# A change to a kernel

A Trainium2 kernel in Tile. Each change is traced through the code before it is run; then its result is given, and at the end why.

## The inputs

From the reference program:

~~~python
D_MODEL = 1024
BATCH = 1
SEQ = 512
DEPTH = 1
DEC_BATCH = 8
DEC_SEQ = 1
PAST_LEN = 4096
PAGE_SIZE = 128
MIX_WIDTH = D_MODEL
N_HEADS = 8
QK_NOPE = 64
QK_ROPE = 32
V_DIM = 64
MLA_WIDTH = N_HEADS * V_DIM
Q_RANK = D_MODEL // 4
KV_RANK = D_MODEL // 8
CHUNK = 128
N_CG = 8
CG_WIDTH = MIX_WIDTH - MLA_WIDTH
CG_DIM = CG_WIDTH // N_CG
D_FF = 2816
CONV_W = 3
PLE_DIM = 256
ROPE_THETA = 10000.0
EPS = 1e-6
Q_BLOCK = 128
SCALE = (QK_NOPE + QK_ROPE) ** -0.5
OFF_KV = Q_RANK
OFF_KR = Q_RANK + KV_RANK
OFF_U = OFF_KR + QK_ROPE
OFF_V = OFF_U + CG_WIDTH
IN_WIDTH = OFF_V + CG_WIDTH
kernel_name = 'hybrid_mla_chunkmlp_convffn_ple_step'
~~~

The reference program's inputs, by name, type and shape:

~~~text
x_prompt: float32 [1, 512, 1024]
x_sample: float32 [8, 1, 1024]
cache_ckv: float32 [1, 320, 128, 128]
cache_krope: float32 [1, 320, 128, 32]
state_conv: float32 [1, 8, 2, 5632]
page_table: int32 [8, 32]
p_prompt: float32 [1, 1, 512, 256]
p_sample: float32 [1, 8, 1, 256]
attn_norm_w: float32 [1, 1024]
w_in: float32 [1, 1024, 1440]
q_norm_w: float32 [1, 256]
w_uq: float32 [1, 256, 768]
q_nope_norm_w: float32 [1, 64]
q_rope_norm_w: float32 [1, 32]
kv_norm_w: float32 [1, 128]
k_rope_norm_w: float32 [1, 32]
w_uk: float32 [1, 128, 8, 64]
k_nope_norm_w: float32 [1, 64]
w_uv: float32 [1, 128, 8, 64]
w_s: float32 [1, 8, 128, 128]
b_s: float32 [1, 8, 128]
w_o: float32 [1, 1024, 1024]
ffn_norm_w: float32 [1, 1024]
w_ff_in: float32 [1, 1024, 5632]
conv_w: float32 [1, 3, 5632]
conv_b: float32 [1, 5632]
w_ff_out: float32 [1, 2816, 1024]
ple_norm_w: float32 [1, 1024]
w_ple_gate: float32 [1, 1024, 1024]
w_ple_proj: float32 [1, 256, 1024]
ple_post_norm_w: float32 [1, 1024]
~~~

## The kernel

This version passes the check below. Parts that the changes do not touch are left out, as marked.

~~~python
from contextlib import ExitStack
import concourse.bass as bass
import concourse.tile as tile
from concourse import mybir, bass_isa
from concourse._compat import with_exitstack
F32 = mybir.dt.float32
F32R = mybir.dt.float32r
BF16 = mybir.dt.bfloat16
I32 = mybir.dt.int32
U32 = mybir.dt.uint32
AF = mybir.ActivationFunctionType
ALU = mybir.AluOpType
AX = mybir.AxisListType
PSUM = bass.MemoryType.PSUM
D = 1024
T = 512
B = 8
NT = T + B
HT = NT // 2
H = 8
DN = 64
DR = 32
DQ = DN + DR
R = 128
NPG = 32
NPOOL = 320
PAGE = 128
CGW = 512
NFF = 22
SCALE = float(DQ) ** -0.5
EPS = 1e-6
NCONST = 1381
NEG = -1.0e30
NU = 20
NW = 9
NWR = 3
NG = 10
NAT = 8
@with_exitstack
def trunk_step(ctx: ExitStack, tc: tile.TileContext, I, O):
    nc = tc.nc
    cp = ctx.enter_context(tc.tile_pool(name="cp", bufs=1))
    up = ctx.enter_context(tc.tile_pool(name="up", bufs=1))
    pmm = ctx.enter_context(tc.tile_pool(name="pmm", bufs=3, space=PSUM))
    pms = ctx.enter_context(tc.tile_pool(name="pms", bufs=2, space=PSUM))
    uid = [0]
    def nm(s):
        uid[0] += 1
        return f"{s}_{uid[0]}"
    def U(dt=F32):
        return up.tile([128, 1040], dt, tag="U", name=nm("u"), bufs=NU)
    def W(dt=F32):
        return up.tile([128, 1024], dt, tag="W", name=nm("w"), bufs=NW)
    def WR(dt=F32):
        return up.tile([128, 1024], dt, tag="WR", name=nm("wr"), bufs=NWR)
    def G(dt=F32):
        return up.tile([128, 520], dt, tag="G", name=nm("g"), bufs=NG)
    def A(dt=F32):
        return up.tile([128, 520], dt, tag="A", name=nm("a"), bufs=NAT)
    def Q():
        return up.tile([128, 512], F32, tag="sq", name=nm("sq"), bufs=3)
    def S(w=16, dt=F32):
        return up.tile([128, w], dt, tag=f"s{w}", name=nm("s"), bufs=10 if w == 16 else 1)
    def const(shape, dt, name):
        return cp.tile(shape, dt, tag=name, name=name)
    def mm():
        return pmm.tile([128, 2, 512], F32, tag="mm", name=nm("mm"))
    def ms():
        return pms.tile([128, 512], F32, tag="ms", name=nm("ms"))
    def u3(t, a, b):
        return t[:, 0:a * b].rearrange("p (a b) -> p a b", a=a)
    def pair(n, dt=F32):
        return [u3(U(dt), 2, NT) for _ in range(n)]
    g_at = const([128, 8], F32, "g_at")
    nc.sync.dma_start(g_at, I["g_at"])
    cst = const([128, NCONST], F32, "cst")
    off = [0]
    def take(n):
        off[0] += n
        return cst[:, off[0] - n:off[0]]
# ... lines 81 to 84 left out
    rope_t = take(320).rearrange("p (t f) -> p t f", t=5)
    ident = take(128)
    trilT = take(128)
    maskf = take(128)
    cw = take(176).rearrange("p (m k) -> p m k", k=4)
    row8 = take(272)
    sel = take(8)
    gqk8 = row8[:8, 0:128].rearrange("p (a d) -> p a d", a=2)
    ws8 = row8[:8, 128:144].rearrange("p (a d) -> p a d", a=2)
    eye8 = row8[:8, 144:272].rearrange("p (a d) -> p a d", a=2)
    ones = const([128, 128], F32, "ones")
    nc.vector.memset(ones, 1.0)
    c3 = const([128, 3], F32, "c3")
    for i, n in enumerate((256, 128, 32)):
        nc.vector.memset(c3[:, i:i + 1], 1.0 / n)
    def sub(dl, src, dh, eng="v"):
        return (nc.vector if eng == "v" else nc.gpsimd).tensor_sub(dl, src, dh.bitcast(F32))
    def split(dh, dl, src, scale=None, h="a", l="v"):
        if h == "a":
            if scale is None:
                nc.scalar.copy(dh, src)
            else:
                nc.scalar.activation(dh, src, AF.Copy, scale=scale)
        else:
            nc.vector.tensor_copy(dh, src)
        if scale is None:
            sub(dl, src, dh, l)
        else:
            nc.vector.scalar_tensor_tensor(dl, src, scale, dh.bitcast(F32), op0=ALU.mult, op1=ALU.subtract)
    def mm3(out, lh, ll, rh, rl, start, stop):
        nc.tensor.matmul(out, lh, rh, start=start, stop=False)
        nc.tensor.matmul(out, lh, rl, start=False, stop=False)
        return nc.tensor.matmul(out, ll, rh, start=False, stop=stop)
    def newton(out, var, y0, t):
        nc.vector.scalar_tensor_tensor(t, var, -0.5, t, op0=ALU.mult, op1=ALU.mult)
        nc.vector.scalar_tensor_tensor(out, t, 1.5, y0, op0=ALU.add, op1=ALU.mult)
    def rsqrt_big(out, var, y0, t):
        nc.scalar.activation(y0, var, AF.Ln)
        nc.scalar.activation(y0, y0, AF.Exp, scale=-0.5)
        nc.scalar.activation(t, y0, AF.Square)
        newton(out, var, y0, t)
    def rsqrt_small(out, var, y, t):
        nc.vector.tensor_scalar(y.bitcast(I32), var.bitcast(I32), 1, None, op0=ALU.arith_shift_right)
        nc.vector.tensor_scalar(y.bitcast(I32), y.bitcast(I32), -1.0, float(0x5F3759DF), op0=ALU.mult, op1=ALU.add)
        for i in range(3):
            nc.vector.tensor_mul(t, y, y)
            newton(out if i == 2 else y, var, y, t)
    wunits = []
    wraw = []
    wtiles = []
    def wq_add(src, w, l="v", scale=None, tile_=W, parts=1):
        cuts = [(i * w // parts, (i + 1) * w // parts) for i in range(parts)]
        wunits.append((src, l, scale or [None] * parts, tile_, cuts))
        return len(wunits) - 1
    def wload(i):
        while len(wraw) <= i:
            src, _, _, _, cuts = wunits[len(wraw)]
            wraw.append(WR())
            for a, b in cuts if len(wraw) == 1 else [(0, cuts[-1][1])]:
                nc.sync.dma_start(wraw[-1][:, a:b], src[:, a:b])
    def wget(i, ahead=3):
        while len(wtiles) < min(i + 1 + ahead, len(wunits)):
            n = len(wtiles)
            wload(n)
            _, l, scale, tile_, cuts = wunits[n]
            wh, wl = tile_(F32R), tile_(F32R)
            for (a, b), sc in zip(cuts, scale):
                split(wh[:, a:b], wl[:, a:b], wraw[n][:, a:b], scale=sc, l=l)
            wraw[n] = None
            wtiles.append((wh, wl))
        return wtiles[i]
    k_qkr = [wq_add(I["w_qkr"][j], 832, tile_=U, parts=1 if j else 2) for j in range(4)]
    k_uq = [wq_add(I["w_uq"][j], 768, scale=[g_q[:, i:i + 1] for i in range(2)], parts=2) for j in range(2)]
    k_u = [wq_add(I["w_u"][m], 1024, l="g") for m in range(4)]
    k_v = [wq_add(I["w_v"][j], 1024, l="g") for j in range(4)]
    class Norm:
        def __init__(self):
            self.acc = None
        def add(self, src):
            q = G()
            nc.scalar.activation(q, src, AF.Square)
            if self.acc is None:
                self.acc = q
            else:
                nc.vector.tensor_add(self.acc, self.acc, q)
        def finish(self, out):
            var, y0, t = G(), G(), G()
            for b in range(2):
                bs = slice(b * HT, (b + 1) * HT)
                ps = ms()
                nc.tensor.matmul(ps[:, 0:HT], ones, self.acc[:, bs], start=True, stop=True)
                nc.vector.tensor_scalar(var[:, bs], ps[:, 0:HT], 1.0 / D, EPS, op0=ALU.mult, op1=ALU.add)
            rsqrt_big(out, var, y0, t)
    nc.scalar.preload_act_table_set("natural_log_exp_and_others")
    TOK = [(0, 128), (128, 128), (256, 128), (384, 128), (512, 8)]
    ORD = (4, 0, 1, 2, 3)
    ps = ms()
    for i in range(7):
        nc.tensor.matmul(ps[:, 0:128], ones, ones, start=True, stop=True)
    xh, xl = [], []
    zps = [mm() for _ in range(3)]
    n0 = Norm()
    wz = []
    rstd_b = const([128, NT], F32, "rstd_b")
    rtok = const([128, 5], F32, "rtok")
    nc.gpsimd.memset(rtok, 1.0)
    def z_mm(t, j):
        t0, n = TOK[t]
        sl = slice(t0, t0 + n)
        wh, wl = wz[j]
        for i in range(2):
            mm3(zps[t // 2][:n, t % 2, 0:416], xh[j][:, i, sl], xl[j][:, i, sl], u3(wh, 2, 416)[:, i], u3(wl, 2, 416)[:, i],
                j == 0 and i == 0, j == 3 and i == 1)
    xr = []
    for j in range(4):
# ... lines 200 to 222 left out
    def u_mm(m):
        wh, wl = wget(k_u[m], 1)
        wh, wl = u3(wh, 8, 128), u3(wl, 8, 128)
        ps = mm()
        for kt in range(8):
            j, i = kt // 2, kt % 2
            for b in range(2):
                bs = slice(b * HT, (b + 1) * HT)
                mm3(ps[:, b, 0:HT], wh[:, kt], wl[:, kt], xh[j][:, i, bs], xl[j][:, i, bs], kt == 0, kt == 7)
        uT[m] = A()
        nc.vector.tensor_mul(u3(uT[m], 2, HT), ps[:, :, 0:HT], u3(rstd_b, 2, HT))
        nc.scalar.activation(uT[m], uT[m], AF.Gelu_apprx_tanh)
# ... lines 235 to 254 left out
    ps = ms()
    for t, (t0, n) in enumerate(TOK):
# ... lines 257 to 260 left out
    def t3(s):
        return s[:, 0:15].rearrange("p (t i) -> p t i", t=5)
# ... lines 263 to 273 left out
    ct_h, ct_l = (up.tile([128, NT], F32R, tag="P2", name=nm("ct"), bufs=2) for _ in range(2))
    def rope_tables(dst, g):
        nc.vector.tensor_mul(dst[:, :, 0:32], rope_t[:, :, 0:32], g.unsqueeze(1).to_broadcast([128, 5, 32]))
        nc.vector.tensor_mul(dst[:, :, 32:48], rope_t[:, :, 32:48], g[:, 16:32].unsqueeze(1).to_broadcast([128, 5, 16]))
        nc.vector.tensor_mul(dst[:, :, 48:64], rope_t[:, :, 48:64], g[:, 0:16].unsqueeze(1).to_broadcast([128, 5, 16]))
    def rope(dst, src, cos, sn, a, b, eng=nc.vector):
        eng.tensor_mul(a, src, cos)
        eng.tensor_mul(b[:, :, 0:16], src[:, :, 16:32], sn[:, :, 0:16])
        eng.tensor_mul(b[:, :, 16:32], src[:, :, 0:16], sn[:, :, 16:32])
        eng.tensor_add(dst, a, b)
# ... lines 284 to 288 left out
    for ts_, ssq in zip(((4, 0, 1), (2, 3)), sqs):
# ... lines 290 to 292 left out
        nc.vector.tensor_scalar(ssq[:, lo:hi], ssq[:, lo:hi], EPS, None, op0=ALU.add)
        rsqrt_small(comb[:, lo:hi], ssq[:, lo:hi], y0[:, lo:hi], tt[:, lo:hi])
        nc.vector.tensor_mul(t3(comb)[:, lo // 3:hi // 3], t3(comb)[:, lo // 3:hi // 3],
                             rtok[:, lo // 3:hi // 3].unsqueeze(2).to_broadcast([128, (hi - lo) // 3, 3]))
        for t in ts_:
            t0, n = TOK[t]
            k = t * 3
            z = zr[t]
            nc.vector.tensor_scalar(z[:, 0:256], z[:, 0:256], comb[:, k:k + 1], None, op0=ALU.mult)
            nc.vector.scalar_tensor_tensor(ctok[:, t], z[:, 256:384], comb[:, k + 1:k + 2], g_kv, op0=ALU.mult, op1=ALU.mult)
            nc.vector.tensor_scalar(kra[:, t * 32:t * 32 + 32], z[:, 384:416], comb[:, k + 2:k + 3], None, op0=ALU.mult)
            pt_ = ms()
            for i in range(2):
                nc.tensor.transpose(pt_[:, i * 128:i * 128 + n], z[:n, i * 128:(i + 1) * 128], ident[:n, :n])
            nc.tensor.transpose(pt_[:, 256:256 + n], ctok[:n, t], ident[:n, :n])
            q = G(F32R)
            qv = q[:, 0:512].rearrange("p (a i n) -> p a i n", a=2, i=2)[:, :, :, 0:n]
            split(qv[:, 0], qv[:, 1], pt_[:, 0:256].rearrange("p (i n) -> p i n", i=2)[:, :, 0:n])
            split(ct_h[:, t0:t0 + n], ct_l[:, t0:t0 + n], pt_[:, 256:256 + n])
            qlat[t] = q
    nc.gpsimd.tensor_copy(cnew, ctok[:8, 4])
# ... lines 314 to 316 left out
    for nme, src in (("ckv", ctok), ("krope", krt)):
        nc.sync.dma_start(O[nme][0:T].rearrange("(t p) f -> p t f", p=128), src[:, 0:4])
        nc.sync.dma_start(O[nme][T:NT], src[:8, 4])
    wuk32 = G()
    nc.sync.dma_start(wuk32[:, 0:512], I["w_uk"])
    wukq = []
    for s in range(2):
        th, tl = (up.tile([128, 2, 260], F32R, tag="P", name=nm("wuk"), bufs=4) for _ in range(2))
        split(th[:, :, 0:256], tl[:, :, 0:256], u3(wuk32, 2, 256))
        wukq.append((th, tl))
    wuq = [wget(k_uq[j], 0) for j in range(2)]
    def h96(t, n=128):
        return t[:n, 0:768].rearrange("p (h d) -> p h d", d=DQ)
    rt = G()
    rt_q = rt[:, 0:320].rearrange("p (t f) -> p t f", t=5)
    rope_tables(rt_q, g_qr)
    qtok, ktok = {}, {}
    stat, rsd = const([128, 5, 24], F32, "stat"), const([128, 5, 24], F32, "rsd")
    nc.gpsimd.memset(stat, 1.0)
    for t in ORD:
        t0, n = TOK[t]
        qtok[t], ktok[t] = U(), U()
        q3, k3 = h96(qtok[t], n), h96(ktok[t], n)
        for hf in range(2):
            wh, wl = wuq[hf]
            pq = ms()
            for i in range(2):
                mm3(pq[:n, 0:384], qlat[t][:, i * 128:i * 128 + n], qlat[t][:, 256 + i * 128:256 + i * 128 + n],
                    u3(wh, 2, 384)[:, i], u3(wl, 2, 384)[:, i], i == 0, i == 1)
            hs = slice(hf * 4, hf * 4 + 4)
            nc.scalar.copy(q3[:, hs], pq[:n, 0:384].rearrange("p (h d) -> p h d", d=DQ))
            sq = Q()
            nc.scalar.activation(sq[:n, 0:384], pq[:n, 0:384], AF.Square)
            s3_ = sq[:n, 0:384].rearrange("p (h d) -> p h d", d=DQ)
            nc.vector.tensor_reduce(stat[:n, t, hf * 4:hf * 4 + 4], s3_[:, :, 0:DN], axis=AX.X, op=ALU.add)
            nc.vector.tensor_reduce(stat[:n, t, 16 + hf * 4:20 + hf * 4], s3_[:, :, DN:DQ], axis=AX.X, op=ALU.add)
        pk = ms()
        for a in range(2):
            mm3(pk[:n, a * 256:a * 256 + 256], ct_h[:, t0:t0 + n], ct_l[:, t0:t0 + n],
                wukq[0][0][:, a, 0:256], wukq[0][1][:, a, 0:256], True, True)
        nc.scalar.copy(k3[:, :, 0:DN], pk[:n].rearrange("p (h d) -> p h d", d=DN))
        sk = Q()
        nc.scalar.activation(sk[:n, 0:512], pk[:n], AF.Square)
        nc.vector.tensor_reduce(stat[:n, t, 8:16], sk[:n, 0:512].rearrange("p (h d) -> p h d", d=DN), axis=AX.X, op=ALU.add)
    u_mm(1)
    nc.vector.tensor_scalar(stat[:, :, 0:16], stat[:, :, 0:16], 1.0 / DN, EPS, op0=ALU.mult, op1=ALU.add)
    nc.vector.tensor_scalar(stat[:, :, 16:24], stat[:, :, 16:24], 1.0 / DR, EPS, op0=ALU.mult, op1=ALU.add)
    yt = G()
    rsqrt_small(rsd.rearrange("p t k -> p (t k)"), stat.rearrange("p t k -> p (t k)"), yt[:, 0:120], yt[:, 120:240])
    for t in ORD:
        n = TOK[t][1]
        eng = nc.gpsimd if t > 1 and t < 4 else nc.vector
        q3, k3 = h96(qtok[t], n), h96(ktok[t], n)
        eng.tensor_mul(k3[:, :, 0:DN], k3[:, :, 0:DN], rsd[:n, t, 8:16].unsqueeze(2).to_broadcast([n, 8, DN]))
        nc.scalar.copy(k3[:, :, DN:DQ], krt[:n, t:t + 1].to_broadcast([n, 8, DR]))
        eng.tensor_mul(q3[:, :, 0:DN], q3[:, :, 0:DN], rsd[:n, t, 0:8].unsqueeze(2).to_broadcast([n, 8, DN]))
        eng.tensor_mul(q3[:, :, DN:DQ], q3[:, :, DN:DQ], rsd[:n, t, 16:24].unsqueeze(2).to_broadcast([n, 8, DR]))
        ab = G()
        rope(q3[:, :, DN:DQ], q3[:, :, DN:DQ], rt_q[:n, t, 0:32].unsqueeze(1).to_broadcast([n, 8, DR]),
             rt_q[:n, t, 32:64].unsqueeze(1).to_broadcast([n, 8, DR]),
             ab[:n, 0:256].rearrange("p (h d) -> p h d", d=DR), ab[:n, 256:512].rearrange("p (h d) -> p h d", d=DR), eng)
    qs_, ks_ = qtok[4], ktok[4]
    qgT = const([96, 8, 8], F32, "qgT")
    ps = ms()
    for h in range(8):
        nc.tensor.transpose(ps[:96, h * 8:h * 8 + 8], qs_[:8, h * DQ:(h + 1) * DQ], ident[:8, :8])
    nc.vector.tensor_scalar(qgT.rearrange("p h b -> p (h b)"), ps[:96, 0:64], gq96[:, 0:1], None, op0=ALU.mult)
    nc.vector.tensor_mul(h96(ks_, 8)[:, :, 0:DN], h96(ks_, 8)[:, :, 0:DN], gqk8[:, 0:1].to_broadcast([8, 8, DN]))
    nc.vector.tensor_mul(qs_[:8, 0:768], qs_[:8, 0:768], ks_[:8, 0:768])
    snew = S()
    nc.vector.tensor_reduce(snew[:8, 0:8], h96(qs_, 8), axis=AX.X, op=ALU.add)
    nc.vector.tensor_scalar(snew[:8, 0:8], snew[:8, 0:8], SCALE, None, op0=ALU.mult)
    snall = const([128, 8, 8], F32, "snall")
    nc.gpsimd.memset(snall, NEG)
    nc.vector.tensor_mul(snall[:8], eye8[:, 0].rearrange("p (b h) -> p b h", b=8), snew[:8, 0:8].unsqueeze(1).to_broadcast([8, 8, 8]))
    nc.vector.tensor_add(snall[:8], snall[:8], eye8[:, 1].rearrange("p (b h) -> p b h", b=8))
    wukT = WR()
    nc.sync.dma_start(wukT[0:64, 0:1024], I["w_ukT"])
    ps = ms()
    for h in range(8):
        nc.tensor.matmul(ps[:, h * 8:h * 8 + 8], wukT[0:64, h * 128:(h + 1) * 128], qgT[0:64, h], start=True, stop=True)
    qtil = const([128, 8, 8], F32, "qtil")
    nc.vector.tensor_copy(qtil.rearrange("p h b -> p (h b)"), ps[:, 0:64])
    qbd = const([128, 8, 4, 8], F32, "qbd")
    nc.gpsimd.memset(qbd, 0.0)
    for j in range(4):
        nc.scalar.copy(qbd[32 * j:32 * j + 32, :, j, :], qgT[64:96].rearrange("p h b -> p b h"))
    bsb = G()
    for i in range(2):
        nc.sync.dma_start(bsb[64 * i:64 * i + 64, 0:512], I["bs2"][i:i + 1].to_broadcast([64, 512]))
    for m in (2, 3):
        u_mm(m)
    vps = [mm() for _ in range(3)]
    for j in range(4):
        wh, wl = wget(k_v[j], 2)
        for i in range(2):
            for t, (t0, n) in enumerate(TOK):
                sl = slice(t0, t0 + n)
                mm3(vps[t // 2][:n, t % 2], xh[j][:, i, sl], xl[j][:, i, sl], u3(wh, 2, 512)[:, i], u3(wl, 2, 512)[:, i],
                    j == 0 and i == 0, j == 3 and i == 1)
    wsr = WR()
    nc.sync.dma_start(wsr[:, 0:1024], I["wsT"])
    nc.vector.tensor_mul(u3(wsr, 8, 128), u3(wsr, 8, 128), trilT.unsqueeze(1).to_broadcast([128, 8, 128]))
    wsh, wsl = W(F32R), W(F32R)
    split(wsh[:, 0:1024], wsl[:, 0:1024], wsr[:, 0:1024])
    sgr = pair(2)
    vg = {}
    for t in ORD:
        n = TOK[t][1]
        vg[t] = G()
        nc.scalar.activation(vg[t][:n, 0:512], vps[t // 2][:n, t % 2], AF.Gelu_apprx_tanh, scale=rtok[:n, t:t + 1])
    tc.keep_in_program_order(nc.scalar.preload_act_table_set("natural_log_exp_and_others"))
    def mix(t):
        t0, n = TOK[t]
        v = vg[t]
        if t == 3:
            nc.sync.dma_start(O["vp"], v[:, 0:512])
        if t == 4:
            nc.sync.dma_start(O["vs"], v[:8, 0:512])
            mx = G()
            m3 = mx[:8, 0:512].rearrange("p (g d) -> p g d", g=8)
            nc.vector.tensor_mul(m3, v[:8, 0:512].rearrange("p (g d) -> p g d", g=8), ws8[:, 0].unsqueeze(2).to_broadcast([8, 8, 64]))
            nc.vector.tensor_add(m3, m3, ws8[:, 1].unsqueeze(2).to_broadcast([8, 8, 64]))
            ps = ms()
            for gp in range(4):
                nc.tensor.transpose(ps[:, gp * 8:gp * 8 + 8], mx[:8, gp * 128:(gp + 1) * 128], ident[:8, :8])
            for gp in range(4):
                nc.vector.tensor_mul(sgr[gp // 2][:, gp % 2, T:NT], ps[:, gp * 8:gp * 8 + 8], uT[gp][:, T:NT])
            return
        vh, vl = A(F32R), A(F32R)
        split(vh[:, 0:512], vl[:, 0:512], v[:, 0:512])
        ps = mm()
        for gp in range(4):
            o = ps[:, gp // 2, (gp % 2) * 256:(gp % 2) * 256 + 256]
            gs = slice(gp * 128, gp * 128 + 128)
            rs = slice(gp * 256, gp * 256 + 256)
            mm3(o, vh[:, gs], vl[:, gs], wsh[:, rs], wsl[:, rs], True, True)
        mt = G()
        mv = u3(mt, 4, 128)
        for i in range(2):
            pr = slice(64 * i, 64 * i + 64)
            for a in range(2):
                nc.vector.tensor_add(mv[pr, 2 * a:2 * a + 2],
                                     ps[pr, a].rearrange("p (g c t) -> p g c t", c=2, t=128)[:, :, i],
                                     u3(bsb, 4, 128)[pr, 2 * a:2 * a + 2])
        for gp in range(4):
            nc.gpsimd.tensor_mul(sgr[gp // 2][:, gp % 2, t0:t0 + n], mv[:, gp], uT[gp][:, t0:t0 + n])
    pts = const([1, 256], I32, "pts")
    nc.sync.dma_start(pts, I["pt"])
    ptq = const([128, 64], I32, "ptq")
    for j in range(4):
        nc.sync.dma_start(
            ptq[32 * j:32 * j + 32], I["pt4"][j:j + 1].to_broadcast([32, 64]))
    idx = const([128, 64], I32, "idx")
    nc.vector.tensor_scalar(idx, ptq, 32.0, pid, op0=ALU.mult, op1=ALU.add)
    page_dma, subs, squares, kmms = [], [], [], []
    pages = {}
    def s_load_group(b, g):
        if g == 0:
            sh, sl = wukq[b % 2]
            hf = "p (a h) -> p a h"
            nc.vector.tensor_copy(sh[:, :, 256:260], qtil[:, :, b].rearrange(hf, a=2))
            nc.vector.tensor_sub(sl[:, :, 256:260], qtil[:, :, b].rearrange(hf, a=2), sh[:, :, 256:260].bitcast(F32))
            pages[b] = (WR(), [])
        krT, pg = pages[b]
        with ExitStack() as es:
            if subs:
                es.enter_context(tc.issue_after(subs[-1].ins))
            nc.gpsimd.indirect_dma_start(
                krT[:, g * 128:(g + 1) * 128], None, I["krT"],
                bass.IndirectOffsetOnAxis(ap=idx.bitcast(U32)[:, b * 8 + g:b * 8 + g + 1], axis=0))
        pv = u3(page_tile(b, g), 4, 256)
        pg.append(pv)
        pi = b * NPG + g * 4
        with ExitStack() as es:
            if pi >= 8:
                es.enter_context(tc.issue_after(page_dma[pi - 5].ins))
            _, rs = nc.values_load_multi_w_load_instructions(
                pts[0:1, pi:pi + 4], engines=[mybir.EngineType.SP],
                skip_runtime_bounds_check_because="the page table only holds pages of the pool")
        for j in range(4):
            page_dma.append(nc.sync.dma_start(pv[:, j], I["pages"][bass.ds(rs[j], 1)].rearrange("a p f -> (a p) f")))
    def page_tile(b, g):
        if b == 0 or (b > 1 and g in (1, 4, 7)):
            return W()
        return U()
    def s_load(b):
        for g in range(8):
            s_load_group(b, g)
    identb = const([128, 128], BF16, "identb")
    nc.vector.tensor_copy(identb, ident)
    maskb = const([128, 128], BF16, "maskb")
    nc.vector.tensor_copy(maskb, maskf)
    wuv32 = G()
    nc.sync.dma_start(wuv32[:, 0:512], I["w_uv"])
    wuv = u3(W(F32R), 2, 512)
    split(wuv[:, 0], wuv[:, 1], wuv32[:, 0:512])
    atr = pair(2)
    pq_ = {}
    def prep_items(hp):
        qk = [None] * 4
        pq_[hp] = [None, None, qk]
        def v_step():
            cs = slice(hp * 128, hp * 128 + 128)
            ps = ms()
            for t in range(4):
                ts_ = slice(t * 128, t * 128 + 128)
                mm3(ps[:, ts_], ct_h[:, ts_], ct_l[:, ts_], wuv[:, 0, cs], wuv[:, 1, cs], True, True)
            vh, vl = G(F32R), G(F32R)
            split(vh[:, 0:512], vl[:, 0:512], ps)
            pq_[hp][0:2] = vh, vl
        def t_step(c, w):
            h = 2 * hp + c
            src, sc = ((qtok, gq96), (ktok, None))[w]
            ps = ms()
            for t in range(4):
                nc.tensor.transpose(ps[:96, t * 128:(t + 1) * 128], src[t][:, h * DQ:(h + 1) * DQ], ident)
            th, tl = (A(F32R), A(F32R)) if c else (G(F32R), G(F32R))
            split(th[:96, 0:512], tl[:96, 0:512], ps[:96], scale=None if sc is None else sc[:, 0:1])
            qk[2 * c + w] = (th, tl)
        return [lambda: t_step(0, 0), lambda: t_step(0, 1), lambda: t_step(1, 0), lambda: t_step(1, 1), v_step]
    pst = {}
    def pa_score(hp, qb):
        qk = pq_[hp][2]
        nk = (qb + 1) * 128
        qs = slice(qb * 128, qb * 128 + 128)
        pS = mm()
        for c in range(2):
            (qh, ql), (kh, kl) = qk[2 * c], qk[2 * c + 1]
            s = pS[:, c, 0:nk]
            nc.tensor.matmul(s, qh[:96, qs], kh[:96, 0:nk], start=True, stop=False)
            nc.tensor.matmul(s, qh[:96, qs], kl[:96, 0:nk], start=False, stop=False)
            nc.tensor.matmul(s, ql[:96, qs], kh[:96, 0:nk], start=False, stop=False)
            nc.tensor.matmul(s[:, nk - 128:nk], identb, maskb, start=False, stop=True)
        mx, sm = S(), S()
        nc.vector.tensor_reduce(mx[:, 0:2], pS[:, :, 0:nk], axis=AX.X, op=ALU.max, negate=True)
        p3 = u3(WR(), 2, 512)
        for c in range(2):
            nc.scalar.activation(p3[:, c, 0:nk], pS[:, c, 0:nk], AF.Exp, bias=mx[:, c:c + 1], accum_out=sm[:, c:c + 1])
        nc.vector.reciprocal(sm[:, 0:2], sm[:, 0:2])
        dg = up.tile([128, 256], F32, tag="dg", name=nm("dg"), bufs=2)
        for c in range(2):
            nc.vector.tensor_scalar(dg[:, c * 128:c * 128 + 128], ident, sm[:, c:c + 1], None, op0=ALU.mult)
        pst[hp, qb] = (p3, dg)
    def pa_t(hp, qb):
        p3, dg = pst[hp, qb]
        pT = mm()
        for k in range(qb + 1):
            for c in range(2):
                o = (k % 2) * 256 + c * 128
                nc.tensor.matmul(pT[:, k // 2, o:o + 128], p3[:, c, k * 128:(k + 1) * 128], dg[:, c * 128:c * 128 + 128],
                                 start=True, stop=True)
        th, tl = U(F32R), U(F32R)
        w = (qb + 1) * 256
        if qb == 0:
            split(th[:, 0:w], tl[:, 0:w], pT[:, 0, 0:w])
        elif qb % 2:
            nb = (qb + 1) // 2
            split(u3(th, 2, 512)[:, 0:nb], u3(tl, 2, 512)[:, 0:nb], pT[:, 0:nb])
        else:
            split(th[:, 0:512], tl[:, 0:512], pT[:, 0])
            split(th[:, 512:768], tl[:, 512:768], pT[:, 1, 0:256])
        pst[hp, qb] = (th, tl)
    def pa_out(hp, qb):
        th, tl = pst.pop((hp, qb))
        vh, vl, _ = pq_[hp]
        qs = slice(qb * 128, qb * 128 + 128)
        po = ms()
        for k in range(qb + 1):
            ks = slice(k * 128, k * 128 + 128)
            mm3(po[:, 0:256], vh[:, ks], vl[:, ks], th[:, k * 256:k * 256 + 256], tl[:, k * 256:k * 256 + 256], k == 0, k == qb)
        for c in range(2):
            pr = slice(64 * c, 64 * c + 64)
            nc.scalar.copy(atr[hp // 2][pr, hp % 2, qs], po[pr, c * 128:c * 128 + 128])
    olT = const([128, 8, 8], F32, "olT")
    csp = {}
    bst = {}
    def s_split(n):
        if n >= 64:
            return
        b, g = n // 8, n % 8
        pv = pages[b][1][g]
        if n < 12:
            t = U(F32R)
            ch, cl = t[:, 0:512], t[:, 512:1024]
        else:
            ch, cl = A(F32R)[:, 0:512], A(F32R)[:, 0:512]
        raw = pv[:, :, 0:128]
        (nc.vector.tensor_copy if n % 2 else nc.scalar.copy)(u3(ch, 4, 128), raw)
        subs.append(sub(u3(cl, 4, 128), raw, u3(ch, 4, 128), "g"))
        csp[n] = (ch, cl)
    def s_page(q):
        n, j = q // 4, q % 4
        b, g = n // 8, n % 8
        if j == 0:
            for m in (n + 2, n + 3):
                if m not in csp and (m == n + 2 or m > 12):
                    s_split(m)
            if g == 0:
                ss = up.tile([128, 256], F32, tag="ss", name=nm("ss"), bufs=2)
                raw = up.tile([128, 256], F32, tag="raw", name=nm("raw"), bufs=2)
                sc = up.tile([128, 288], F32, tag="sc", name=nm("sc"), bufs=2)
                nc.gpsimd.memset(sc[:, 264:288], 0.0)
                nc.vector.tensor_copy(sc[:, 256:264], snall[:, b])
                bst[b] = (ss, raw, sc)
        ss, raw, sc = bst[b]
        sh, sl = wukq[b % 2]
        ch, cl = csp[n]
        krT, pg = pages[b]
        if j == 0:
            pr = ms()
            nc.tensor.matmul(pr[:, 0:32], krT[:, g * 128:(g + 1) * 128], qbd[:, b].rearrange("p j h -> p (j h)"),
                             start=True, stop=True)
            nc.scalar.copy(sc[:, g * 32:(g + 1) * 32], pr[:, 0:32])
        c = g * 4 + j
        ps = mm()
        js = slice(j * 128, j * 128 + 128)
        for a in range(2):
            last = mm3(ps[:, a, 0:260], ch[:, js], cl[:, js], sh[:, a], sl[:, a], True, True)
        kmms.append(last)
        sq = Q()
        squares.append(nc.scalar.activation(u3(sq, 2, 256), ps[:, :, 0:256], AF.Square))
        nc.scalar.copy(raw[:, c * 8:c * 8 + 8].rearrange("p (a h) -> p a h", a=2), ps[:, :, 256:260])
        nc.vector.tensor_reduce(ss[:, c * 8:c * 8 + 8], sq.rearrange("p (h d) -> p h d", d=DN), axis=AX.X, op=ALU.add)
        if j == 3:
            csp.pop(n)
            if g == 7:
                pages[b] = (None, pg)
                steps.extend(s_softmax(b))
    def s_softmax(b):
        ss, raw, scp = bst[b]
        sc = scp[:, 0:264]
        s3 = sc.rearrange("p (c h) -> p c h", h=8)
        yt = G()
        y0, t = yt[:, 0:256], yt[:, 256:512]
        m1, m2, psum = S(), S(), S()
        def act(*args, **kw):
            with tc.issue_after(squares[-1].ins):
                nc.scalar.activation(*args, **kw)
        bst[b] = (scp, psum)
        return [
            lambda: nc.gpsimd.tensor_scalar(ss, ss, 1.0 / DN, EPS, op0=ALU.mult, op1=ALU.add),
            lambda: act(y0, ss, AF.Ln),
            lambda: act(y0, y0, AF.Exp, scale=-0.5),
            lambda: act(t, y0, AF.Square),
            lambda: nc.gpsimd.tensor_mul(raw, raw, y0),
            lambda: newton(raw, ss, raw, t),
            lambda: nc.vector.tensor_add(sc[:, 0:256], sc[:, 0:256], raw),
            lambda: nc.vector.tensor_reduce(m1[:, 0:8], s3.rearrange("p c h -> p h c"), axis=AX.X, op=ALU.max),
            lambda: nc.gpsimd.partition_all_reduce(m2[:, 0:8], m1[:, 0:8], 128, bass_isa.ReduceOp.max),
            lambda: nc.gpsimd.tensor_sub(s3, s3, m2[:, 0:8].unsqueeze(1).to_broadcast([128, 33, 8])),
            lambda: act(sc, sc, AF.Exp),
            lambda: nc.vector.tensor_reduce(psum[:, 0:8], s3.rearrange("p c h -> p h c"), axis=AX.X, op=ALU.add),
        ]
    def s_pv(b):
        scp, psum = bst.pop(b)
        pg = pages.pop(b)[1]
        po = ms()
        for c in range(32):
            q = 32 * (c % 4)
            nc.tensor.matmul(po[q:q + 32, 0:128], scp[:, c * 8:c * 8 + 32], pg[c // 4][:, c % 4, 128:256],
                             start=(c < 4), stop=(c >= 29), tile_position=(0, q))
        nc.tensor.matmul(po[0:32, 0:128], scp[:8, 256:288], cnew, start=False, stop=True, tile_position=(0, 0))
        bst[b] = (po, psum)
    def s_out(b):
        po, psum = bst.pop(b)
        ol = Q()[:, 0:128]
        with tc.issue_after(squares[-1].ins):
            nc.scalar.copy(ol, po[:, 0:128])
        bst[b] = (ol, psum)
    def s_fin(b):
        ol, psum = bst.pop(b)
        pt_ = ms()
        with tc.issue_after(kmms[-1].ins):
            nc.tensor.matmul(pt_[:, 0:8], ol, sel, start=True, stop=True)
        nc.tensor.matmul(pt_[:, 8:16], ones, psum[:, 0:8], start=True, stop=True)
        rc = S()
        nc.vector.reciprocal(rc[:, 0:8], pt_[:, 8:16])
        nc.vector.tensor_mul(olT[:, :, b], pt_[:, 0:8], rc[:, 0:8])
    cur, steps = [0], []
    def split_all(tiles, l):
        hs, ls = [], []
        for v in tiles:
            hs += pair(1, F32R)
            ls += pair(1, F32R)
            split(hs[-1], ls[-1], v, l=l)
        return hs, ls
    def s_pages(k):
        for _ in range(k):
            s_page(cur[0])
            cur[0] += 1
            if steps and cur[0] % 32 > 3:
                f = steps.pop(0)
                if f:
                    f()
    s_load(0)
    s_split(0)
    s_split(1)
    p0 = prep_items(0)
    mix(4)
    p0[0]()
    mix(0)
    p0[1]()
    mix(1)
    mix(2)
    p0[4]()
    mix(3)
    p0[2]()
    p0[3]()
    blocks = [(hp, qb) for hp in range(4) for qb in range(4)]
    pa_score(0, 0)
    for i, (hp, qb) in enumerate(blocks):
        if qb == 0 and hp < 3:
            pitems = prep_items(hp + 1)
        if i + 1 < 16:
            if qb == 3:
                pitems[4]()
            pa_score(*blocks[i + 1])
        s_pages(1)
        pa_t(hp, qb)
        for it in pitems[qb:(qb + 1 if qb < 2 else 4)] if hp < 3 and qb < 3 else ():
            it()
        s_pages(1)
        pa_out(hp, qb)
        if i >= 10 and i < 14:
            s_load_group(1, i - 10)
    k_o = [wq_add(I["w_o"][m], 1024) for m in range(8)]
    while cur[0] < 256:
        n = cur[0] // 4
        b, g = n // 8, n % 8
        s_pages(4)
        if n + 4 < 16:
            s_load_group((n + 4) // 8, (n + 4) % 8)
        if g == 5:
            s_pv(b - 1)
            steps.extend([None, lambda b=b: s_out(b - 1), None, None, lambda b=b: s_fin(b - 1)])
        if 16 <= n + 6 < 64:
            s_load_group((n + 6) // 8, (n + 6) % 8)
        if n == 60:
            sgh, sgl = split_all(sgr, "g")
        if n == 63:
            wget(k_o[0], 2)
    for f in steps:
        f()
    s_pv(7)
    s_out(7)
    s_fin(7)
    wuv32 = G()
    nc.sync.dma_start(wuv32[:, 0:512], I["w_uv"])
    ps = ms()
    for gp in range(4):
        nc.tensor.matmul(ps[:, gp * 16:gp * 16 + 16], wuv32[:, gp * 128:(gp + 1) * 128],
                         olT[:, 2 * gp:2 * gp + 2].rearrange("p h b -> p (h b)"), start=True, stop=True)
    for i in range(2):
        pr = slice(64 * i, 64 * i + 64)
        for a in range(2):
            src = ps[pr, a * 32:a * 32 + 32].rearrange("p (g h b) -> p g h b", h=2, b=8)[:, :, i]
            nc.vector.tensor_copy(atr[a][pr, :, T:NT], src)
    ath, atl = split_all(atr, "v")
    x = pair(4)
    for j in range(4):
        nc.sync.dma_start(x[j], I["xT"][j])
    THIRDS = [(0, 8), (8, 8), (16, 6)]
    k_fi, k_fo = {}, {}
    for th, (f0, nf) in enumerate(THIRDS):
        for f in range(f0, f0 + nf):
            for m in (f, NFF + f):
# ... lines 784 to 787 left out
    k_pg = [wq_add(I["w_pg"][m], 1024) for m in range(8)]
    def proj(k, acts, nk, order=None):
        wh, wl = wget(k)
        wh, wl = u3(wh, nk, 128), u3(wl, nk, 128)
        ps = mm()
        order = order or list(range(nk))
        for n_, kt in enumerate(order):
            ah, al = acts(kt)
            for b in range(2):
                bs = slice(b * HT, (b + 1) * HT)
                mm3(ps[:, b, 0:HT], wh[:, kt], wl[:, kt], ah[:, bs], al[:, bs], n_ == 0, n_ == nk - 1)
        return ps
    def cat(kt):
        if kt < 4:
            return ath[kt // 2][:, kt % 2], atl[kt // 2][:, kt % 2]
        kt -= 4
        return sgh[kt // 2][:, kt % 2], sgl[kt // 2][:, kt % 2]
    def halves(v):
        return v.rearrange("p (b t) -> p b t", b=2)
# ... lines 807 to 809 left out
        ps = proj(k_o[m], cat, 8, [4, 5, 6, 7, 0, 1, 2, 3])
# ... lines 811 to 819 left out
    hb = up.tile([128, 44, 8], F32, tag="P2", name="hb", bufs=2)
    convb = up.tile([128, 44, 10], F32, tag="P2", name="convb", bufs=2)
# ... lines 822 to 829 left out
    NA = 4
    abuf = []
    for i in range(NA):
        t = up.tile([128, NT + 2], F32, tag="P", name=nm("abuf"), bufs=4)
# ... lines 834 to 837 left out
    def ff_half(m):
        ps = proj(k_fi[m], lambda kt: (hnh[kt // 2][:, kt % 2], hnl[kt // 2][:, kt % 2]), 8)
        a = abuf[acnt[0] % NA]
        acnt[0] += 1
        nc.vector.tensor_mul(halves(a[:, 2:]), ps[:, :, 0:HT], halves(rstd_b))
        c = A()
        nc.scalar.activation(c[:, 0:T], a[:, 2:T + 2], AF.Identity, scale=cw[:, m, 2:3], bias=cw[:, m, 3:4])
        nc.vector.scalar_tensor_tensor(c[:, 0:T], a[:, 1:T + 1], cw[:, m, 1:2], c[:, 0:T], op0=ALU.mult, op1=ALU.add)
        nc.vector.scalar_tensor_tensor(c[:, 0:T], a[:, 0:T], cw[:, m, 0:1], c[:, 0:T], op0=ALU.mult, op1=ALU.add)
        nc.vector.scalar_tensor_tensor(c[:, T:NT], a[:, T + 2:NT + 2], cw[:, m, 2:3], hb[:, m], op0=ALU.mult, op1=ALU.add)
        nc.scalar.copy(convb[:, m], a[:, T:NT + 2])
        return c
# ... lines 850 to 879 left out
        wh, wl = wget(k_pp[a])
        wh = wh[:, 0:1024].rearrange("p (m k c) -> p m k c", m=4, k=2)
        wl = wl[:, 0:1024].rearrange("p (m k c) -> p m k c", m=4, k=2)
# ... lines 883 to 895 left out
        ps = proj(k_pg[m], lambda kt: (hph[kt // 2][:, kt % 2], hpl[kt // 2][:, kt % 2]), 8)
# ... lines 897 to 904 left out
def _layout(inp):
# ... lines 906 to 909 left out
    def tiles(w):
        k, m = w.shape
        return ac(w.reshape(k // 128, 128, m // 128, 128).transpose(2, 1, 0, 3))
    def vec(v):
        return v.reshape(-1, 128).T
# ... lines 915 to 925 left out
    def over(r, n=128):
        return np.broadcast_to(np.reshape(r, (1, -1)), (n, np.size(r)))
    def col(v):
        return np.concatenate([v, np.ones(128 - v.size, f)])[:, None]
# ... lines 930 to 935 left out
    a["cst"] = np.concatenate(
        [vec(g["ffn_norm_w"][0]), vec(g["ple_norm_w"][0]), vec(g["ple_post_norm_w"][0]),
# ... lines 938 to 941 left out
         np.tile(np.eye(32, 8, dtype=f), (4, 1))], 1)
# ... lines 943 to 947 left out
    a["w_u"] = tiles(w[:, 416:928]).reshape(4, 128, 1024)
# ... lines 949 to 968 left out
_OUTS = {"yT": (8, 128, NT), "ckv": (NT, R), "krope": (NT, DR), "vp": (128, CGW), "vs": (8, CGW),
         "conv": (128, 44, 10), "convh": (128, 44, 8)}
def kernel(**inputs):
# ... lines 972 to 976 left out
    I = {k: nc.dram_tensor(k, v.shape, mybir.dt.from_np(v.dtype), kind="ExternalInput").ap() for k, v in arrays.items()}
    O = {k: nc.dram_tensor("out_" + k, s, F32, kind="ExternalOutput").ap() for k, s in _OUTS.items()}
# ... lines 979 to 995 left out
~~~

## The check

Each version is built for the chip and then run in the instruction-level simulator with its race detector on. The run must end, and the outputs must be finite and agree with the reference within bounds. A version can fail by a data race, a semaphore race, a deadlock, NaN or inf, wrong values, a read of memory that it has not written, or a refusal by the build. The simulator fills memory that was never written with NaN and refuses most reads of bytes that still belong to an earlier tile. Tile gives a tile its slot at its first write; tiles of one tag take their slots in the order in which the code first writes them, while other ready work may be reordered; a deadlock over slots is found when the kernel is built.

## Change 1, to the kernel above

~~~diff
--- before.py
+++ after.py
@@ -36,6 +36,7 @@
 NWR = 3
 NG = 10
 NAT = 8
+KRQ = 2
 @with_exitstack
 def trunk_step(ctx: ExitStack, tc: tile.TileContext, I, O):
     nc = tc.nc
@@ -115,6 +116,10 @@
         nc.tensor.matmul(out, lh, rh, start=start, stop=False)
         nc.tensor.matmul(out, lh, rl, start=False, stop=False)
         return nc.tensor.matmul(out, ll, rh, start=False, stop=stop)
+    def mm_cols(out, lhsT, rhs):
+        for q in range(0, 128, 32):
+            r = nc.tensor.matmul(out[q:q + 32], lhsT[:, q:q + 32], rhs, start=True, stop=True, tile_position=(0, q))
+        return r
     def newton(out, var, y0, t):
         nc.vector.scalar_tensor_tensor(t, var, -0.5, t, op0=ALU.mult, op1=ALU.mult)
         nc.vector.scalar_tensor_tensor(out, t, 1.5, y0, op0=ALU.add, op1=ALU.mult)
@@ -406,14 +411,6 @@
         nc.sync.dma_start(bsb[64 * i:64 * i + 64, 0:512], I["bs2"][i:i + 1].to_broadcast([64, 512]))
     for m in (2, 3):
         u_mm(m)
-    vps = [mm() for _ in range(3)]
-    for j in range(4):
-        wh, wl = wget(k_v[j], 2)
-        for i in range(2):
-            for t, (t0, n) in enumerate(TOK):
-                sl = slice(t0, t0 + n)
-                mm3(vps[t // 2][:n, t % 2], xh[j][:, i, sl], xl[j][:, i, sl], u3(wh, 2, 512)[:, i], u3(wl, 2, 512)[:, i],
-                    j == 0 and i == 0, j == 3 and i == 1)
     wsr = WR()
     nc.sync.dma_start(wsr[:, 0:1024], I["wsT"])
     nc.vector.tensor_mul(u3(wsr, 8, 128), u3(wsr, 8, 128), trilT.unsqueeze(1).to_broadcast([128, 8, 128]))
@@ -421,11 +418,17 @@
     split(wsh[:, 0:1024], wsl[:, 0:1024], wsr[:, 0:1024])
     sgr = pair(2)
     vg = {}
-    for t in ORD:
-        n = TOK[t][1]
+    def v_mm(t):
+        t0, n = TOK[t]
+        sl = slice(t0, t0 + n)
+        ps = mm()
+        for j in range(4):
+            wh, wl = wget(k_v[j], 3 - j)
+            for i in range(2):
+                mm3(ps[:n, 0], xh[j][:, i, sl], xl[j][:, i, sl], u3(wh, 2, 512)[:, i], u3(wl, 2, 512)[:, i],
+                    j == 0 and i == 0, j == 3 and i == 1)
         vg[t] = G()
-        nc.scalar.activation(vg[t][:n, 0:512], vps[t // 2][:n, t % 2], AF.Gelu_apprx_tanh, scale=rtok[:n, t:t + 1])
-    tc.keep_in_program_order(nc.scalar.preload_act_table_set("natural_log_exp_and_others"))
+        nc.scalar.activation(vg[t][:n, 0:512], ps[:n, 0], AF.Gelu_apprx_tanh, scale=rtok[:n, t:t + 1])
     def mix(t):
         t0, n = TOK[t]
         v = vg[t]
@@ -554,18 +557,16 @@
         for c in range(2):
             nc.scalar.activation(p3[:, c, 0:nk], pS[:, c, 0:nk], AF.Exp, bias=mx[:, c:c + 1], accum_out=sm[:, c:c + 1])
         nc.vector.reciprocal(sm[:, 0:2], sm[:, 0:2])
-        dg = up.tile([128, 256], F32, tag="dg", name=nm("dg"), bufs=2)
         for c in range(2):
-            nc.vector.tensor_scalar(dg[:, c * 128:c * 128 + 128], ident, sm[:, c:c + 1], None, op0=ALU.mult)
-        pst[hp, qb] = (p3, dg)
+            nc.vector.tensor_scalar(p3[:, c, 0:nk], p3[:, c, 0:nk], sm[:, c:c + 1], None, op0=ALU.mult)
+        pst[hp, qb] = p3
     def pa_t(hp, qb):
-        p3, dg = pst[hp, qb]
+        p3 = pst[hp, qb]
         pT = mm()
         for k in range(qb + 1):
             for c in range(2):
                 o = (k % 2) * 256 + c * 128
-                nc.tensor.matmul(pT[:, k // 2, o:o + 128], p3[:, c, k * 128:(k + 1) * 128], dg[:, c * 128:c * 128 + 128],
-                                 start=True, stop=True)
+                nc.tensor.transpose(pT[:, k // 2, o:o + 128], p3[:, c, k * 128:(k + 1) * 128], ident)
         th, tl = U(F32R), U(F32R)
         w = (qb + 1) * 256
         if qb == 0:
@@ -623,11 +624,12 @@
         sh, sl = wukq[b % 2]
         ch, cl = csp[n]
         krT, pg = pages[b]
-        if j == 0:
+        if j == 0 and g % KRQ == 0:
             pr = ms()
-            nc.tensor.matmul(pr[:, 0:32], krT[:, g * 128:(g + 1) * 128], qbd[:, b].rearrange("p j h -> p (j h)"),
-                             start=True, stop=True)
-            nc.scalar.copy(sc[:, g * 32:(g + 1) * 32], pr[:, 0:32])
+            for i in range(KRQ):
+                mm_cols(pr[:, 32 * i:32 * i + 32], krT[:, (g + i) * 128:(g + i + 1) * 128],
+                        qbd[:, b].rearrange("p j h -> p (j h)"))
+            nc.scalar.copy(sc[:, g * 32:(g + KRQ) * 32], pr[:, 0:KRQ * 32])
         c = g * 4 + j
         ps = mm()
         js = slice(j * 128, j * 128 + 128)
@@ -688,8 +690,8 @@
         ol, psum = bst.pop(b)
         pt_ = ms()
         with tc.issue_after(kmms[-1].ins):
-            nc.tensor.matmul(pt_[:, 0:8], ol, sel, start=True, stop=True)
-        nc.tensor.matmul(pt_[:, 8:16], ones, psum[:, 0:8], start=True, stop=True)
+            mm_cols(pt_[:, 0:8], ol, sel)
+        mm_cols(pt_[:, 8:16], ones, psum[:, 0:8])
         rc = S()
         nc.vector.reciprocal(rc[:, 0:8], pt_[:, 8:16])
         nc.vector.tensor_mul(olT[:, :, b], pt_[:, 0:8], rc[:, 0:8])
@@ -709,16 +711,22 @@
                 f = steps.pop(0)
                 if f:
                     f()
+    p0 = prep_items(0)
+    v_mm(4)
+    v_mm(0)
+    mix(4)
+    v_mm(1)
+    mix(0)
+    v_mm(2)
+    mix(1)
+    v_mm(3)
+    tc.keep_in_program_order(nc.scalar.preload_act_table_set("natural_log_exp_and_others"))
     s_load(0)
     s_split(0)
     s_split(1)
-    p0 = prep_items(0)
-    mix(4)
     p0[0]()
-    mix(0)
+    mix(2)
     p0[1]()
-    mix(1)
-    mix(2)
     p0[4]()
     mix(3)
     p0[2]()
@@ -728,18 +736,26 @@
     for i, (hp, qb) in enumerate(blocks):
         if qb == 0 and hp < 3:
             pitems = prep_items(hp + 1)
-        if i + 1 < 16:
-            if qb == 3:
-                pitems[4]()
-            pa_score(*blocks[i + 1])
-        s_pages(1)
-        pa_t(hp, qb)
-        for it in pitems[qb:(qb + 1 if qb < 2 else 4)] if hp < 3 and qb < 3 else ():
-            it()
-        s_pages(1)
-        pa_out(hp, qb)
+        its = pitems[2 * qb:2 * qb + 2] if hp < 3 and qb < 2 else []
+        if qb == 2 and hp < 3:
+            its = [pitems[4]]
+        for o in "SPTIPVI":
+            if o == "S" and i + 1 < 16:
+                pa_score(*blocks[i + 1])
+            elif o == "P":
+                s_pages(1)
+            elif o == "T":
+                pa_t(hp, qb)
+            elif o == "I" and its:
+                its.pop(0)()
+            elif o == "O":
+                pa_out(hp, qb)
+            elif o == "V" and i:
+                pa_out(*blocks[i - 1])
         if i >= 10 and i < 14:
             s_load_group(1, i - 10)
+    if "V" in "SPTIPVI":
+        pa_out(*blocks[15])
     k_o = [wq_add(I["w_o"][m], 1024) for m in range(8)]
     while cur[0] < 256:
         n = cur[0] // 4
~~~

### Trace

1. The hunks.
- `KRQ = 2`; `mm_cols`: four matmuls, one per 32-column tile, each `start=True`.
- The `vps` loop becomes `v_mm(t)`: one `mm()` tile per token tile, `wget(k_v[j], 3 - j)`, tags W, WR and G.
- `pa_score` and `pa_t`: `dg` goes, `p3` is scaled in place, `pT` comes from `transpose`.
- `s_page`: rope scores for two groups at once, reading `krT` for g+1.
- `s_fin`: `mm_cols` into `pt_`.
- Prologue reordered; `s_load(0)` now follows `v_mm(3)`.
- Block loop "SPTIPVI": `pa_out` one block late, prep items earlier.
- Lines 200 to 254 and part of `s_page` are left out.

2. Tag W in `v_mm`, `NW = 9`. At this point the queue holds `k_qkr` 0..3, `k_uq` 4..5, `k_u` 6..9 and `k_v` 10..13. `u_mm(3)` calls `wget(9, 1)`, so index 10 is split already and takes 2 W. `wsh, wsl` take 2 more and live until `mix(3)`. `v_mm(4)` with j=0 calls `wget(10, 3)`, bound min(14, 14), and splits 11, 12, 13 into 6 W. All four pairs are read by every `v_mm`, up to `v_mm(3)`.
Is the count above nine? 8 + 2 = 10 W tiles. `wuv` comes later in writing order? It does not: `wuv = u3(W(F32R), 2, 512)` is written at top level before the prologue, so it precedes `v_mm(4)`.

3. The W first-write order is therefore: `k_u[3]` pair, `k_v[0]` h and l (1, 2), `wsh`, `wsl` (3, 4), `wuv` (5), `k_v[1]` (6, 7), `k_v[2]` (8, 9), `k_v[3]` h (10), `k_v[3]` l (11). The `k_u[3]` pair is released after `u_mm(3)`, so tiles 1 to 9 all find slots. Tile 10 needs one of them released.
- `k_v[0]`, `k_v[1]`, `k_v[2]`: the last reader is `v_mm(3)`. Their matmuls for j=0..2 do not depend on `k_v[3]` by data. A release of `k_v[0]` needs the j=0 matmuls of all five `v_mm` calls to run first. Each call writes its own `ps = mm()`, and the pool `pmm` has `bufs=3`. A `ps` tile is released only after the Gelu, which follows the j=3 matmuls, which need tile 10. So `v_mm(4)` and `v_mm(0)` hold two slots. The next `mm` tile in writing order is `v_mm(1)`'s, since `mix(4)` uses only `ms()`; it takes the third. Next is `mix(0)`'s `ps`, then `v_mm(2)`'s, and no slot is left. `v_mm(2)` and `v_mm(3)` never start, so `k_v[0..2]` stay live.
- `wsh`, `wsl`: read in `mix(0..3)`, which need `vg[t]`, which needs tile 10.
- `wuv`: read by `v_step` for hp = 0..3. Could all four run early? `v_step` reads `ct_h`, `ct_l` and writes `ms()` and `vh, vl = G(F32R), G(F32R)`. Tag G is first written in code order, and `vg[4]` precedes these G tiles. `vg[4]` is written by the Gelu that needs tile 10. So `wuv` is not released either. Even one freed slot would leave tile 11 without one.

4. How did the passing code stay within nine? There `wget(k_v[j], 2)` ran j outermost, with all five token tiles in three `vps` tiles. `k_v[0]` was released after the j=0 pass. At j=0 it held 10, 11, 12 (6 W), at j=1 it added 13 (8 W), and `wsh`, `wsl`, `wuv` came after the loop. The change makes all eight weight tiles live together with three longer-lived tiles: 11 against 9. Could the left-out lines alter this? They may split earlier `k_u` units, whose pairs release after their `u_mm`; the eleven tiles above are all fixed by printed lines. The cycle is: tile 10 waits on a W release, and every W release waits on tile 10. A slot deadlock is found at build.

5. `mm_cols` legality. `out[q:q + 32]` starts at partition q with `tile_position=(0, q)`. The Trainium skill, "TensorE: Matmul & The Clock Gate", states that the column tile must match the output's start partition and the row tile the operands' start partition; both operands start at partition 0. In `s_page`, `pr[:, 0:32]` and `pr[:, 32:64]` share one bank. The Trainium skill, "PSUM — Partial Sum Buffer", says a first matmul clears written-bits, not data, and different column tiles may share a bank; nothing accumulates here, so the first block survives for the copy of `pr[:, 0:64]`. `s_fin` closes the same way.

6. `krT` for g+1. Are those columns gathered before the read? For b=0, `s_load(0)` loads all eight. For b=1, groups 0..3 load at i=10..13 and `cur` reaches 32 at loop end. In the while loop n=8 (g=0) reads groups 0, 1. After n=8 group 4 loads, n=9 group 5, n=10 reads 2, 3 and then loads 6, n=11 loads 7, n=12 reads 4, 5, n=14 reads 6, 7. For b≥2, group n+6 is loaded after n, six ahead: n=16 reads groups 16 and 17, loaded after n=10 and 11. `sc[:, 192:256]` at g=6 is the last copy, in range. Every gather precedes its read.

7. `pa_t` transpose. `p3` is F32 from `WR()`, `ident` F32, the output F32 PSUM. Scaling rows by `sm` and transposing gives what multiplying by the diagonal gave. The in-place `tensor_scalar` covers the same range it reads.

8. Block loop indices. At i=0 the string runs `pa_score(0,1)`, `pa_t(0,0)`, no `pa_out`. At i=1, `pa_out(0,0)` pops `pst[0,0]`, set by `pa_t` at i=0. At i=3, `pa_score(1,0)` needs `qk` of hp=1, filled by items 0..3 at i=0, 1. At i=4, `pa_out(0,3)` reads `pq_[0]`, still present. `pq_[1]` gets `vh, vl` at i=2, read first at i=5. After the loop `pa_out(3,3)` covers the last block. The longer lives of G and A tiles could strain `NG` and `NAT`, but those tiles are written after the cycle of step 3.

9. Table sets. Gelu for `v_mm(3)` precedes the preload in code; the compiler places loads where needed, so this affects time only.

10. Weighing. Steps 5 to 9 close. Steps 2 to 4 give a slot cycle on tag W that holds on every schedule: eleven tiles must be live with nine slots, and the tenth, `k_v[3]`'s high half, cannot be written. It arises in `v_mm(4)`, ahead of any run-time fault. The forecast is a deadlock reported when the kernel is built.

Verdict before the run: it deadlocks (chance of passing: 4 in 100).

### Result

The version deadlocked.

~~~text
DeadlockException: Deadlock detected!
Tile sc_610_3490 (needed by I-3491, InstMemset from kernel.py::620) is waiting for a slot of tag 'sc' of pool 'up' (bufs=2); all of that tag's slots are held by sc_250_1577, sc_503_2820.
Tile abuf_1294_7784 (needed by I-7785, InstMemset from kernel.py::850) is waiting for a slot of tag 'P' of pool 'up' (bufs=4); all of that tag's slots are held by wuk_96_561, wuk_97_562, wuk_98_565, wuk_99_566.
Tile w_184_1081 (needed by I-1083, InstTensorCopy from kernel.py::106) is waiting for a slot of tag 'W' of pool 'up' (bufs=9); all of that tag's slots are held by w_163_980, w_164_981, w_168_1039, w_169_1040, w_173_1060, w_178_1069, w_179_1070, w_181_1075, w_182_1076.
If the tiles on a line above must be live at the same time, raise bufs= for their tag or give some of them another tag.
  line 996, in kernel: with tile.TileContext(nc) as tc:
~~~

## Trying a fix

Steps 2 and 3 found it: in the W line, `w_184_1081` is `k_v[3]`'s high half, and the nine holders are `k_v[0..2]`'s six tiles, `wsh`, `wsl` and `wuv`. Moving `wsh` and `wsl` to tag U leaves nine W tiles and keeps the interleaving.

~~~diff
--- before.py
+++ after.py
@@ -415,5 +415,5 @@
     nc.sync.dma_start(wsr[:, 0:1024], I["wsT"])
     nc.vector.tensor_mul(u3(wsr, 8, 128), u3(wsr, 8, 128), trilT.unsqueeze(1).to_broadcast([128, 8, 128]))
-    wsh, wsl = W(F32R), W(F32R)
+    wsh, wsl = U(F32R), U(F32R)
     split(wsh[:, 0:1024], wsl[:, 0:1024], wsr[:, 0:1024])
     sgr = pair(2)
~~~

W then holds `k_v`'s eight tiles and `wuv`, nine of nine. Tag U likely holds eight `xh`/`xl` tiles, eight of `qtok`/`ktok`, two of `sgr` and these two: 20 of 20. Should `sgr` wait, `v_mm(3)` can still finish and free `xh`. Space does not grow. In the block loop G reaches ten, A eight and U 18, all within bounds. A left-out U tile or a hidden fault remains the risk. Chance of passing: 84 in 100.

The patched version passed the check.

The run bears out the count on tag W: with `wsh` and `wsl` on tag U the build and the check pass, though the patched version was not run on a chip. The patch cures the fault by lifting two tiles out of W, and it gives up two U slots until `mix(3)`, but no part of the change. The count of 20 on tag U guesses at left-out lines, where `xh` and `xl` are made.

## Why change 1 failed

A tag must have a slot for every tile that has to be live before any of its holders can be released. This rests on Tile's slot handling: a tile takes its slot at its first write and frees it after its last reader. In the starting kernel `j` ran outermost and `wsh`, `wsl` and `wuv` followed the loop, so early weight pairs could be freed to make room for them.

On a chip. The build stops while the instructions are being ordered, so no program exists and nothing reaches a chip.

The trace in hindsight. Steps 2 and 3 decided it, and they hold: the release order they give is what the build met, and taking two tiles off W was enough. Step 1 is false in its last item: `s_page` is printed whole, and of lines 200 to 254 only 200 to 222 and 235 to 254 are left out, with `u_mm` printed between them. This did not affect the verdict. Step 4 set the left-out lines aside, and the results bear that out. The doubt in step 8 over `NG` and `NAT` was not reached by the failing build; the patched version keeps both bounds and the order of the prep items, and it passed. It also keeps step 5's `mm_cols` as it was, so that too passed, in the simulator.

To carry over. When a change lengthens the lives of tiles, as turning a matmul loop from weights-outermost to tokens-outermost can, count the tiles of each tag that must be live before any of them can be released, and compare with `bufs`. A longer-lived tile of the same tag written earlier counts if its release waits on a tile still to be written.
